# A change to a kernel

A Trainium2 kernel in raw Bass. Each change is traced through the code before it is run; then its result is given, and at the end why.

## The inputs

From the reference program:

~~~python
D_MODEL = 1024
BATCH = 1
SEQ = 256
DEPTH = 1
DEC_BATCH = 1
DEC_SEQ = 1024
PAST_LEN = 128
GLA_HEADS = 4
GLA_DK = 64
GLA_DV = 128
GLA_QK_WIDTH = GLA_HEADS * GLA_DK
GLA_WIDTH = GLA_HEADS * GLA_DV
GLA_GATE_RANK = 16
GLA_GATE_TAU = 16.0
GLA_CHUNK = 64
RWKV_HEAD = 64
RWKV_WIDTH = D_MODEL - GLA_WIDTH
RWKV_HEADS = RWKV_WIDTH // RWKV_HEAD
RWKV_DECAY_RANK = 64
RWKV_AAA_RANK = 64
RWKV_GATE_RANK = 128
RWKV_GN_EPS = 64e-5
MIX_WIDTH = GLA_WIDTH + RWKV_WIDTH
GLA_SPLITS = (GLA_QK_WIDTH, GLA_QK_WIDTH, GLA_WIDTH, GLA_WIDTH, GLA_GATE_RANK, GLA_GATE_RANK)
RWKV_SPLITS = (RWKV_WIDTH, RWKV_WIDTH, RWKV_WIDTH, RWKV_DECAY_RANK, RWKV_DECAY_RANK, RWKV_AAA_RANK, RWKV_GATE_RANK)
GLA_COLS = sum(GLA_SPLITS)
RWKV_COLS = sum(RWKV_SPLITS)
IN_COLS = GLA_COLS + RWKV_COLS
D_FF = 2816
MEM_TOKENS = 256
MEM_HEADS = 4
MEM_HEAD_DIM = D_MODEL // MEM_HEADS
LN_EPS = 1e-5
DEEPNORM_ALPHA = (2.0 * DEPTH) ** 0.25
DEEPNORM_BETA = (8.0 * DEPTH) ** -0.25
~~~

The reference program's inputs, by name, type and shape:

~~~text
x_prompt: float32 [1, 256, 1024]
x_sample: float32 [1, 1024, 1024]
mem_prompt: float32 [1, 256, 1024]
mem_sample: float32 [1, 256, 1024]
ffn1_w_in: float32 [1, 1024, 5632]
ffn1_w_out: float32 [1, 2816, 1024]
ln_ffn1_g: float32 [1, 1024]
ln_ffn1_b: float32 [1, 1024]
mix_w_in: float32 [1, 1024, 3424]
gla_gate_up_fwd: float32 [1, 16, 256]
gla_gate_b_fwd: float32 [1, 256]
gla_gate_up_bwd: float32 [1, 16, 256]
gla_gate_b_bwd: float32 [1, 256]
gla_norm_g: float32 [1, 512]
rwkv_mu_prev: float32 [1, 1856]
rwkv_mu_next: float32 [1, 1856]
rwkv_w0_fwd: float32 [1, 512]
rwkv_w_up_fwd: float32 [1, 64, 512]
rwkv_w0_bwd: float32 [1, 512]
rwkv_w_up_bwd: float32 [1, 64, 512]
rwkv_a0: float32 [1, 512]
rwkv_a_up: float32 [1, 64, 512]
rwkv_g_up: float32 [1, 128, 512]
rwkv_k_k: float32 [1, 512]
rwkv_k_a: float32 [1, 512]
rwkv_r_k: float32 [1, 8, 64]
rwkv_lnx_g: float32 [1, 512]
rwkv_lnx_b: float32 [1, 512]
mix_w_out: float32 [1, 1024, 1024]
ln_mix_g: float32 [1, 1024]
ln_mix_b: float32 [1, 1024]
mem_ln_g: float32 [1, 1024]
mem_ln_b: float32 [1, 1024]
ca_w_q: float32 [1, 1024, 1024]
ca_w_kv: float32 [1, 1024, 2048]
ca_w_o: float32 [1, 1024, 1024]
ln_ca_g: float32 [1, 1024]
ln_ca_b: float32 [1, 1024]
ffn2_w_in: float32 [1, 1024, 5632]
ffn2_w_out: float32 [1, 2816, 1024]
ln_ffn2_g: float32 [1, 1024]
ln_ffn2_b: float32 [1, 1024]
~~~

## The kernel

This version passes the check below. Parts that the changes do not touch are left out, as marked.

~~~python
from contextlib import ExitStack
import numpy as np
import concourse.bass as bass
from concourse import mybir
ALU = mybir.AluOpType
ACT = mybir.ActivationFunctionType
F32 = mybir.dt.float32
F32R = mybir.dt.float32r
U32 = mybir.dt.uint32
P = 128
D = 1024
KT = D // P
T_PROMPT, T_SAMPLE = 256, 1024
T = T_PROMPT + T_SAMPLE
D_FF = 2816
FT = D_FF // P
BANK = 512
TOKEN_CHUNKS = ((0, 512), (512, 512), (1024, 256))
ALPHA = 2.0 ** 0.25
LN_EPS = 1e-5
NT = 256
GLA_DK, GLA_DV, GLA_TAU = 64, 128, 16.0
C = 64
N_CHUNKS = T // C
# ... lines 25 to 28 left out
MIX_TILES = 27
# ... lines 30 to 35 left out
KK_COL, B_COL, PACK = K_COL + C, K_COL + 2 * C, K_COL + 3 * C
MEM_T = 512
VEC_NAMES = ("ln_ffn1_g", "ln_ffn1_b", "ln_mix_g", "ln_mix_b", "mem_ln_g", "mem_ln_b",
             "ln_ca_g", "ln_ca_b", "ln_ffn2_g", "ln_ffn2_b")
VEC = {n: KT * i for i, n in enumerate(VEC_NAMES)}
GLA_B = KT * len(VEC_NAMES)
# ... lines 42 to 47 left out
class Memory:
    def __init__(self, nc, ctx, tag):
        self.nc, self.ctx, self.tag, self.sems = nc, ctx, tag, []
        ctx.callback(self.clear_semaphores)
# ... lines 52 to 55 left out
                def _(sp):
                    for s in self.sems:
                        sp.sem_clear(s)
    def sb(self, name, shape, dt=F32):
        return self.ctx.enter_context(self.nc.sbuf_tensor(f"{self.tag}_{name}", shape, dt))
    def psum(self):
        return self.ctx.enter_context(self.nc.psum_tensor(f"{self.tag}_psum", [P, 8 * BANK], F32))
    def sem(self, name):
# ... lines 64 to 70 stand in the diff
        vec_in, high, low = m.sem("vec_in"), m.sem("high"), m.sem("low")
        block = ctx.enter_context(nc.Block())
        @block.sync
        def _(sp):
# ... lines 75 to 80 stand in the diff
            for k in range(KT):
                act.wait_ge(x_in[k], 16)
                nc.scalar.copy(xh[:, k, :], x32[:, k, :]).then_inc(high, 1)
        @block.vector
        def _(dve):
            for k in range(KT):
                dve.wait_ge(high, k + 1)
# ... lines 88 to 98 stand in the diff
        wo_l = m.sb("wo_l", [P, 2, D], F32R)
        hid = m.sb("hid", [P, T])
        hid_h = m.sb("hid_h", [P, T], F32R)
# ... lines 102 to 108 stand in the diff
        silu_done, hid_done, hid_high, hid_split = m.sem("silu_done"), m.sem("hid_done"), m.sem("hid_high"), m.sem("hid_split")
        added = m.sem("added")
        OUTS = KT * len(TOKEN_CHUNKS)
        WAIT_GROUPS = 4
        PER_GROUP = OUTS // (2 * KT - WAIT_GROUPS)
        block = ctx.enter_context(nc.Block())
        def pairs(engine, step):
            with engine.Fori(0, (FT - 2) // 2) as i:
                for u in (1, 2):
                    step(2 * i + u, u % 2)
# ... lines 119 to 134 stand in the diff
                g, k = n // KT, n % KT
                at, cols = (gate_at, up_at)[g], slice(n * P, (n + 1) * P)
                for j, (w, x) in enumerate(((wi_h, xh), (wi_h, xl), (wi_l, xh))):
                    for c, (t0, tn) in enumerate(TOKEN_CHUNKS):
                        mm = nc.tensor.matmul(ps[:, at + c * BANK:at + c * BANK + tn], w[:, slot, cols], x[:, k, t0:t0 + tn],
# ... lines 140 to 142 left out
            def expand(f, slot, s):
                o, (t0, tn) = s // 3, TOKEN_CHUNKS[s % 3]
                pe.wait_ge(added, OUTS * f + s + 1)
                at = out_at + s % 2 * BANK
# ... lines 147 to 201 left out
        def _(dve):
# ... lines 203 to 208 left out
            def accumulate(f):
                for s in range(OUTS):
                    o, (t0, tn) = s // 3, TOKEN_CHUNKS[s % 3]
                    dve.wait_ge(out_done, OUTS * f + s + 1)
                    at = out_at + s % 2 * BANK
# ... lines 214 to 233 left out
                    step(2 * i + u, u % 2)
# ... lines 235 to 250 stand in the diff
        def steps(engine, step, last=n_tiles):
            step(0, 0, 0, True)
            step(1, 1, 0, True)
            with engine.Fori(1, last // 2) as i:
                step(2 * i, 0, i, False)
                step(2 * i + 1, 1, i, False)
            if last % 2:
# ... lines 258 to 267 stand in the diff
                    sp.dma_start(spill[1], spill[0]).then_inc(spilled, 16)
            steps(sp, move)
            if spill is not None:
                sp.wait_ge(spilled, 16)
        @block.tensor
        def _(pe):
            def product_of(n, u, half, first):
                pe.wait_ge(split, n + 1)
                pe.wait_ge(emptied, n + 1)
                for k in range(KT):
                    for j, (w, x) in enumerate(((w_h, xh), (w_h, xl), (w_l, xh))):
                        for c, (t0, tn) in enumerate(chunks):
                            at = (3 * u + c) * BANK
                            mm = nc.tensor.matmul(ps[:, at:at + tn], w[:, u, k * P:(k + 1) * P], x[:, k, t0:t0 + tn],
                                                  start=(k == 0 and j == 0), stop=(k == KT - 1 and j == 2))
                mm.then_inc(product, 1)
            steps(pe, product_of)
# ... lines 285 to 311 left out
        def _(dve):
            dve.sem_inc(emptied, 2)
            def low_part(n, u, half, first=False):
                dve.wait_ge(high, n + 1)
                nc.vector.tensor_tensor(w_l[:, u, :], raw[:, u, :], w_h[:, u, :], ALU.subtract).then_inc(split, 1)
            def add(n, u, half, first):
                dve.wait_ge(product, n + 1)
                nc.vector.scalar_tensor_tensor(dest[:, n, :], dest[:, n, :], scale, ps[:, 3 * u * BANK:3 * u * BANK + tokens],
                                               ALU.mult, ALU.add).then_inc(emptied, 1)
# ... lines 321 to 323 left out
            if mode == "add":
                low_part(0, 0, 0)
                low_part(1, 1, 0)
                if reload is not None:
                    dve.wait_ge(reloaded, 16)
                steps(dve, step, n_tiles - 2)
                add(n_tiles - 2, n_tiles % 2, (n_tiles - 2) // 2, False)
# ... lines 331 to 337 stand in the diff
        squares = m.sb("squares", [P, 2, KT, NT])
# ... lines 339 to 345 left out
        block = ctx.enter_context(nc.Block())
# ... lines 347 to 405 left out
        def _(act):
            act.wait_ge(const_set, 1)
            def square(s):
# ... lines 409 to 411 left out
                nc.scalar.activation(squares[:, s % 2], acc[:, :, tok(s)], ACT.Square).then_inc(squared, 1)
            square(0)
            for s in range(steps):
# ... lines 415 to 417 left out
                nc.scalar.activation(rstd[:, s % 2, :], var_ps(s), ACT.Sqrt, bias=eps[:]).then_inc(rooted, 1)
# ... lines 419 to 421 left out
                for k in range(HALF):
                    nc.scalar.activation(acc[:, k, tok(s)], acc[:, k, tok(s)], ACT.Identity,
                                         bias=vecs[:, bias + k:bias + k + 1],
                                         scale=vecs[:, gain + k:gain + k + 1]).then_inc(affine_a, 1)
                if out_d is None:
                    act.wait_ge(affine_v, HALF * (s + 1))
# ... lines 428 to 433 stand in the diff
                    pool.wait_ge(high, s + 1)
                    nc.gpsimd.tensor_tensor(xl[:, :, tok(s)], acc[:, :, tok(s)], xh[:, :, tok(s)],
                                            ALU.subtract).then_inc(low, 1)
        else:
            @block.sync
            def _(sp):
                for s in range(steps):
                    sp.wait_ge(affine_a, HALF * (s + 1))
                    sp.wait_ge(affine_v, HALF * (s + 1))
                    sp.dma_start(out_d[:, :, tok(s)], acc[:, :, tok(s)]).then_inc(stored, 16)
                sp.wait_ge(stored, 16 * steps)
def gla_prepare_phase(nc, a, proj_d, vecs, v, q_in, k_in, q_st, k_out, decay, spare, consts_sb):
    with ExitStack() as ctx:
        m = Memory(nc, ctx, "glap")
        q, k = m.sb("q", [P, 2, T]), m.sb("k", [P, 2, T])
# ... lines 449 to 455 stand in the diff
        ps = m.psum()
        loaded, v_loaded, logit = m.sem("loaded"), m.sem("v_loaded"), m.sem("logit")
# ... lines 458 to 461 left out
        block = ctx.enter_context(nc.Block())
        @block.sync
        def _(sp):
            loads = [(low, proj_d[LOW_TILE]), (up, a["gla_up"]), (keep, a["keep"])]
            loads += [(q[:, t], proj_d[Q_TILE + t]) for t in range(2)] + [(k[:, t], proj_d[K_TILE + t]) for t in range(2)]
            for dst, src in loads:
                sp.dma_start(dst if isinstance(dst, bass.AP) else dst[:], src).then_inc(loaded, 16)
            for t in range(4):
                sp.dma_start(v[:, t], proj_d[V_TILE + t]).then_inc(v_loaded, 16)
            sp.dma_start(consts_sb[:], a["consts"]).then_inc(consts_in, 16)
            sp.wait_ge(v_loaded, 64)
            sp.wait_ge(consts_in, 16)
        @block.tensor
        def _(pe):
            pe.wait_ge(loaded, 16 * 7)
            for n, (d, t) in enumerate(units):
                if n >= 2:
                    pe.wait_ge(step_a, 2 * n - 3)
                for c, (t0, tn) in enumerate(TOKEN_CHUNKS):
                    at = (3 * (n % 2) + c) * BANK
                    mm = nc.tensor.matmul(ps[:, at:at + tn], up[:, (2 * d + t) * P:(2 * d + t + 1) * P],
                                          low[:, t0:t0 + tn], start=True, stop=True)
                mm.then_inc(logit, 1)
# ... lines 485 to 535 left out
        def _(pool):
            pool.wait_ge(loaded, 16 * 7)
            for n, (d, t) in enumerate(units):
                e = scratch(n)[3]
                pool.wait_ge(expd, 4 * n + 4)
                nc.gpsimd.tensor_tensor(k_in[d][:, t], k[:, t], e[1], ALU.mult).then_inc(done_p, 1)
                nc.gpsimd.tensor_tensor(k_out[d][:, t], k[:, t], e[3], ALU.mult).then_inc(done_p, 1)
# ... lines 543 to 576 left out
def gla_scan_phase(nc, v, q_in, k_in, q_st, k_out, decay, out, consts):
    with ExitStack() as ctx:
# ... lines 579 to 581 left out
        q_now = per_dir("q_now", [P, 2, C])
        v_now, ko_pair = per_dir("v_now", [P, 4, C]), per_dir("ko_pair", [P, 2, 2, C])
        v_rows, kt_pair = per_dir("v_rows", [P, 2, P]), per_dir("kt_pair", [P, 2, 2, C])
        state = per_dir("state", [P, 2, P])
        mark = m.sb("mark", [P, 2])
# ... lines 587 to 593 stand in the diff
        cleared, out_zeroed = m.sem("cleared"), m.sem("out_zeroed")
        block = ctx.enter_context(nc.Block())
        def sequences(engine, step, start=None):
            for s, (c0, cn) in enumerate(SEQ_CHUNKS):
# ... lines 598 to 600 left out
                with engine.Fori(1, cn) as i:
                    step(i + c0, (i + c0, i * -1 + (c0 + cn - 1)), False)
        @block.gpsimd
        def _(pool):
# ... lines 605 to 620 stand in the diff
        def _(pe):
            def work(n, chunk, first):
# ... lines 623 to 635 stand in the diff
                    pe.wait_ge(staged[d], 3 * n + 3)
                    pe.wait_ge(paired[d], 2 * n + 2)
                    if not first:
                        pe.wait_ge(masked[d], n)
                    for p in range(2):
                        mm = nc.tensor.matmul(bank(d, S_AT)[:, p * C:(p + 1) * C],
                                              k_pair[d][:, p].rearrange("p a t -> p (a t)"), q_now[d][:, p], start=True, stop=True)
                    mm.then_inc(scored[d], 1)
# ... lines 644 to 651 stand in the diff
                    pe.wait_ge(masked[d], n + 1)
                    if first:
                        pe.wait_ge(cleared, 2)
                    else:
                        pe.wait_ge(added[d], n)
                        pe.wait_ge(updated[d], 2 * n)
# ... lines 658 to 662 left out
                    mm.then_inc(outed[d], 1)
            def start(s, c0):
                pe.wait_ge(cleared, 2 * s + 2)
            sequences(pe, work, start)
        @block.scalar
        def _(act):
            def rows(n, chunk, first):
                for d in range(2):
# ... lines 671 to 679 stand in the diff
            dve.wait_ge(zeroed, 2)
            nc.vector.memset(out[:], 0.0).then_inc(out_zeroed, 1)
            dve.wait_ge(out_zeroed, 1)
            def start(s, c0):
                for d in range(2):
                    if s:
                        dve.wait_ge(updated[d], 2 * c0)
                        dve.wait_ge(outed[d], c0)
                    nc.vector.memset(state[d][:], 0.0).then_inc(cleared, 1)
                dve.wait_ge(cleared, 2 * s + 2)
            def work(n, chunk, first):
                for d in range(2):
                    at = bass.ds(chunk[d] * C, C)
                    mask = pair_mask.unsqueeze(1).broadcast_to([P, 2, 2, C])
                    if not first:
                        dve.wait_ge(outed[d], n)
# ... lines 696 to 699 left out
                for d in range(2):
                    dve.wait_ge(scored[d], n + 1)
                    if not first:
                        dve.wait_ge(outed[d], n)
# ... lines 704 to 711 left out
                for d in range(2):
                    dve.wait_ge(outed[d], n + 1)
                    at = bass.ds(chunk[d] * C, C)
                    if not first:
                        dve.wait_ge(added[1 - d], n)
                    nc.vector.tensor_tensor(out[:, :, at], out[:, :, at],
                                            bank(d, O_AT)[:, 0:4 * C].rearrange("p (h t) -> p h t", t=C), ALU.add).then_inc(added[d], 1)
# ... lines 719 to 725 stand in the diff
        m = Memory(nc, ctx, "glaf")
# ... lines 727 to 729 left out
        loaded, squared, summed, logged, rooted, gated, eps_set = m.sem("loaded"), m.sem("squared"), m.sem("summed"), m.sem("logged"), m.sem("rooted"), m.sem("gated"), m.sem("eps_set")
        silued = m.sem("silued")
        block = ctx.enter_context(nc.Block())
        @block.sync
        def _(sp):
            sp.dma_start(g[:], proj_d[G_TILE:G_TILE + 4].rearrange("n p t -> p n t")).then_inc(loaded, 16)
        @block.tensor
        def _(pe):
            for h in range(4):
                pe.wait_ge(squared, h + 1)
                if h >= 2:
                    pe.wait_ge(logged, h - 1)
                for c, (t0, tn) in enumerate(TOKEN_CHUNKS):
                    at = (3 * (h % 2) + c) * BANK
                    mm = nc.tensor.matmul(ps[:, at:at + tn], consts["ones"], sq[:, h, t0:t0 + tn], start=True, stop=True)
                mm.then_inc(summed, 1)
        @block.scalar
        def _(act):
            for h in range(4):
                nc.scalar.activation(sq[:, h], out[:, h], ACT.Square).then_inc(squared, 1)
            act.wait_ge(loaded, 16)
            nc.scalar.activation(g[:], g[:], ACT.Silu).then_inc(silued, 1)
            act.wait_ge(eps_set, 1)
            for h in range(4):
                act.wait_ge(summed, h + 1)
                nc.scalar.activation(rstd[:, h], ps[:, 3 * (h % 2) * BANK:3 * (h % 2) * BANK + T], ACT.Ln,
                                     bias=eps[:], scale=1 / GLA_DV).then_inc(logged, 1)
            for h in range(4):
                act.wait_ge(logged, h + 1)
                nc.scalar.activation(rstd[:, h], rstd[:, h], ACT.Exp, scale=-0.5).then_inc(rooted, 1)
        @block.vector
        def _(dve):
            nc.vector.memset(eps[:], LN_EPS).then_inc(eps_set, 1)
            dve.wait_ge(silued, 1)
            for h in range(4):
                nc.vector.tensor_scalar(g[:, h], g[:, h], vecs[:, GLA_G + h:GLA_G + h + 1], None, ALU.mult).then_inc(gated, 1)
            for h in range(4):
                dve.wait_ge(squared, h + 1)
                dve.wait_ge(gated, 4 + h)
                nc.vector.tensor_tensor(out[:, h], out[:, h], g[:, h], ALU.mult).then_inc(gated, 1)
            for h in range(4):
                dve.wait_ge(gated, 5 + h)
                dve.wait_ge(rooted, h + 1)
                nc.vector.tensor_tensor(out[:, h], out[:, h], rstd[:, h], ALU.mult)
# ... lines 774 to 777 left out
        raw2 = m.sb("raw", [P, 2, 3, T])
# ... lines 779 to 782 left out
        lora, keep = m.sb("lora", [P, 4 * P]), m.sb("keep", [P, T])
# ... lines 784 to 787 left out
        small_in, keep_in, lora_in, loaded = m.sem("small_in"), m.sem("keep_in"), m.sem("lora_in"), [m.sem("loaded0"), m.sem("loaded1")]
# ... lines 789 to 796 left out
        block = ctx.enter_context(nc.Block())
# ... lines 798 to 805 left out
            def load(t):
                for j, tile in enumerate((R_TILE, KR_TILE, VR_TILE)):
                    sp.dma_start(raw2[:, t % 2, j], proj_d[tile + t]).then_inc(loaded[t % 2], 16)
# ... lines 809 to 961 left out
def rwkv_scan_phase(nc, pack_d, out, consts):
    with ExitStack() as ctx:
# ... lines 964 to 969 left out
        a_pair, b_rows, k_rows, v_rows, v_stack = (per_slot(n, s) for n, s in (
            ("a_pair", PAIR), ("b_rows", PAIR), ("k_rows", PAIR), ("v_rows", PAIR), ("v_stack", STACK)))
# ... lines 972 to 978 left out
        bank = lambda d, i: ps[:, (4 * d + i) * BANK:(4 * d + i + 1) * BANK]
        BX, KX, TURN, ST = range(4)
        as_pair = lambda ap: ap.rearrange("p (q h t) -> p q h t", h=2, t=C)
        as_stack = lambda ap: ap[:, 0:4 * C].rearrange("p (q t) -> p q t", t=C)
        both = lambda ap: ap.unsqueeze(2).broadcast_to(PAIR)
        tiles = lambda ap: ap.unsqueeze(1).broadcast_to([P, 4] + list(ap.shape[1:]))
        flat = lambda ap: ap.rearrange("p h t -> p (h t)")
        by_head = lambda ap: ap.rearrange("p (h t) -> p h t", t=C)
        ident, twice_ident = consts["ident"], consts["twice_ident"]
        stack_ident = twice_ident[:, 0:C]
        def mask(name, d, level=0, width=C):
            at = (level * 2 + d) * width
            return consts[name][:, at:at + width]
        each = lambda name: [m_.sem(f"{name}{d}") for d in range(2)]
        loaded, exps, grown_2, a_2, v_2, a_r, b_2, k_2 = (each(n) for n in ("loaded", "exps", "grown_2", "a_2", "v_2", "a_r", "b_2", "k_2"))
        with_b, with_k, masked, turned, rows, stacked = (each(n) for n in ("with_b", "with_k", "masked", "turned", "rows", "stacked"))
# ... lines 995 to 998 left out
        zeroed, out_zeroed = m_.sem("zeroed"), m_.sem("out_zeroed")
        block = ctx.enter_context(nc.Block())
        now = lambda d: slice(1, C + 1) if d == 0 else slice(0, C)
        before = lambda d: slice(0, C) if d == 0 else slice(1, C + 1)
# ... lines 1003 to 1019 left out
        def _(sp):
            def load(m, sample):
                for d in DIRS:
                    after(sp, b_2[d], m, m, 1)
                    after(sp, k_2[d], m, m, 1)
                    after(sp, v_2[d], m, m, 1)
                    sp.dma_start(pack[d][:], pack_d[chunk_of(m, sample)[d]]).then_inc(loaded[d], 16)
            load(0, False)
            steps(sp, lambda n, slot, more, sample, next_sample: load(n + 1, next_sample) if more else None)
# ... lines 1029 to 1196 left out
        def _(dve):
# ... lines 1198 to 1243 left out
            def step(n, slot, more, sample, next_sample):
# ... lines 1245 to 1263 left out
                for d in DIRS:
                    dve.wait_ge(y_done[d], n + 1)
                    after(dve, y_added[1 - d], n, n, 1)
                    at = bass.ds(chunk_of(n, sample)[d] * C, C)
                    nc.vector.tensor_tensor(out[:, :, at], out[:, :, at], as_stack(bank(d, ST)), ALU.add).then_inc(y_added[d], 1)
# ... lines 1269 to 1274 left out
            masks_k(0, 0)
# ... lines 1276 to 1282 stand in the diff
        bonus, gate = m.sb("bonus", [P, 4, T]), m.sb("gate", [P, 4, T])
# ... lines 1284 to 1288 left out
        block = ctx.enter_context(nc.Block())
        @block.sync
# ... lines 1291 to 1296 stand in the diff
                for t0, tn in TOKEN_CHUNKS:
                    mm = nc.tensor.matmul(bank[:, t0:t0 + tn], consts["head_ones"], src[:, t0:t0 + tn], start=True, stop=True)
# ... lines 1299 to 1325 left out
        def _(dve):
            nc.vector.memset(eps[:], RWKV_GN_EPS).then_inc(eps_set, 1)
            for t in range(4):
                dve.wait_ge(summed, t + 1)
                nc.vector.scalar_tensor_tensor(out[:, t], sets[t % 2], -1 / C, out[:, t], ALU.mult, ALU.add).then_inc(centred, 1)
            for t in range(4):
                dve.wait_ge(rooted, t + 1)
                nc.vector.scalar_tensor_tensor(out[:, t], out[:, t], vecs[:, LNX_G + t:LNX_G + t + 1], rstd[:, t],
                                               ALU.mult, ALU.mult).then_inc(scaled, 1)
                dve.wait_ge(scaled, t + 1)
                dve.wait_ge(biased, t + 1)
                nc.vector.tensor_tensor(out[:, t], out[:, t], bonus[:, t], ALU.add).then_inc(raised, 1)
        @block.gpsimd
        def _(pool):
            pool.wait_ge(gate_in, 16)
# ... lines 1341 to 1351 stand in the diff
                nc.scalar.copy(xh[:, k, :], acc[:, k, :]).then_inc(high, 1)
        @block.vector
        def _(dve):
# ... lines 1355 to 1368 stand in the diff
        v_raw = [probs[:].rearrange("p h m -> p (h m)")[:, 0:2 * M], probs[:].rearrange("p h m -> p (h m)")[:, 2 * M:4 * M]]
        S_AT, T_AT, O_AT = 0, 2 * BANK, 4 * BANK
        keys_in, v_in = m.sem("keys_in"), [m.sem("v_in0"), m.sem("v_in1")]
        v_turned, v_set = m.sem("v_turned"), m.sem("v_set")
        staged, scored, topped, negated, expd, inverted, normed = (
            m.sem(n) for n in ("staged", "scored", "topped", "negated", "expd", "inverted", "normed"))
        turned, t_set, outed, high, low = (m.sem(n) for n in ("turned", "t_set", "outed", "high", "low"))
        block = ctx.enter_context(nc.Block())
        heads = lambda ap: ap.rearrange("p (h m) -> p h m", h=HEADS)
        N, N0 = T // P, T_PROMPT // P
        def tiles(engine, begin, end):
# ... lines 1380 to 1383 left out
            with engine.Fori(N0, N - 1) as n:
                begin(n + 1, 1, False)
                end(n, 1, False)
# ... lines 1387 to 1392 stand in the diff
                    sp.wait_ge(v_turned, j - 1)
                sp.dma_start(v_raw[j % 2], kv_d[KT + j]).then_inc(v_in[j % 2], 16)
        @block.gpsimd
        def _(pool):
            def stage(n, s, first):
                if not first:
                    pool.wait_ge(scored, n)
                nc.gpsimd.tensor_copy(q_now[:], q[:, :, bass.ds(n * P, P)]).then_inc(staged, 1)
# ... lines 1401 to 1406 stand in the diff
                    pe.wait_ge(v_set, j - 1)
                for i in range(4):
                    mm = nc.tensor.transpose(ps[:, j % 2 * BANK + i * P:j % 2 * BANK + (i + 1) * P], v_raw[j % 2][:, i * P:(i + 1) * P], ident)
# ... lines 1410 to 1412 left out
            def score(n, s, first):
                pe.wait_ge(staged, n + 1)
# ... lines 1415 to 1420 left out
                mm.then_inc(scored, 1)
            def answer(n, s, first):
# ... lines 1423 to 1425 left out
                for h in range(HEADS):
                    for j in range(2):
                        at = T_AT + (2 * h + j) * P
# ... lines 1429 to 1469 left out
        def _(dve):
            def softmax(n, s, first):
                dve.wait_ge(scored, n + 1)
                nc.vector.tensor_reduce(top[:], heads(ps[:, S_AT:S_AT + 2 * BANK]), mybir.AxisListType.X, ALU.max).then_inc(topped, 1)
# ... lines 1474 to 1478 left out
                nc.vector.tensor_tensor(probs[:], probs[:], inverse[:].unsqueeze(2).broadcast_to([P, HEADS, M]), ALU.mult).then_inc(normed, 1)
            def low_part(n, s, first):
                dve.wait_ge(high, n + 1)
                at = bass.ds(n * P, P)
# ... lines 1483 to 1506 stand in the diff
        consts["pair"] = consts["pair"].rearrange("p (a t) -> p a t", t=C)
        with ExitStack() as ctx:
            m = Memory(nc, ctx, "gla")
            v = m.sb("v", [P, 4, T])
# ... lines 1511 to 1522 stand in the diff
    pack_d = nc.dram_tensor("pack", (N_CHUNKS, P, 4, PACK), F32, kind="Internal").ap()
    side_d = nc.dram_tensor("side", (2, P, 4, T), F32, kind="Internal").ap()
    kv_d = nc.dram_tensor("kv", (2 * KT, P, MEM_T), F32, kind="Internal").ap()
    with ExitStack() as ctx:
        m = Memory(nc, ctx, "main")
        vecs = m.sb("vecs", [P, a["vecs"].shape[1]])
        mean_ones = m.sb("mean_ones", [P, P])
        acc = m.sb("acc", [P, KT, T])
        set_ones(nc, mean_ones)
# ... lines 1532 to 1569 stand in the diff
        @block.vector
        def _(dve):
            nc.vector.memset(ones[:], 1.0 / D)
def constant_table():
# ... lines 1574 to 1578 left out
    before = [s < tok, s > tok]
# ... lines 1580 to 1583 left out
    parts = {"ident": np.eye(P), "pair": pair, "ones": np.ones((P, P)), "head_ones": own @ own.T, "twice_ident": np.tile(s == tok, (1, 2)),
# ... lines 1585 to 1588 left out
CONST = {}
for _name, _value in constant_table().items():
    CONST[_name] = (sum(w for _, w in CONST.values()), _value.shape[1])
# ... lines 1592 to 1627 left out
    out["mix_w_in"] = output_tiles(np.concatenate([q, k, v, gg, r, kr, vr, wdf, wdb, ad, gdf, gdb, pad, gd], 1))
# ... lines 1629 to 1633 left out
    out["keep"] = np.tile((np.arange(T) % C != 0).astype(np.float32), (P, 1))
# ... lines 1635 to 1641 left out
    out_d = nc.dram_tensor("y_dram", (P, KT, T), F32, kind="ExternalOutput").ap()
# ... lines 1643 to 1646 left out
~~~

## The check

Each version is built for the chip and then run in the instruction-level simulator with its race detector on. The run must end, and the outputs must be finite and agree with the reference within bounds. A version can fail by a data race, a semaphore race, a deadlock, NaN or inf, wrong values, a read of memory that it has not written, or a refusal by the build. The simulator fills memory that was never written with NaN and refuses most reads of bytes that still belong to an earlier tile.

## Change 1, to the kernel above

~~~diff
--- before.py
+++ after.py
@@ -64,7 +64,24 @@
         s = self.ctx.enter_context(self.nc.semaphore(f"{self.tag}_{name}"))
         self.sems.append(s)
         return s
-def load_phase(nc, x_d, vec_d, x32, xh, xl, vecs):
+class LinearWeights:
+    def __init__(self, nc, ctx, tag, w_d):
+        m = Memory(nc, ctx, tag + "_w")
+        self.tiles, self.raw = w_d, m.sb("raw", [P, 2, KT * P])
+        self.loaded = [m.sem(f"loaded{u}") for u in range(2)]
+    def start(self, engine):
+        for u in range(2):
+            engine.dma_start(self.raw[:, u, :], self.tiles[u]).then_inc(self.loaded[u], 16)
+class FfnWeights:
+    def __init__(self, nc, ctx, tag, w_in_d, w_out_d):
+        m = Memory(nc, ctx, tag + "_w")
+        self.w_in, self.w_out = w_in_d, w_out_d
+        self.raw_in, self.raw_out = m.sb("raw_in", [P, 2 * KT * P]), m.sb("raw_out", [P, D])
+        self.in_loaded, self.out_loaded = m.sem("in_loaded"), m.sem("out_loaded")
+    def start(self, engine):
+        engine.dma_start(self.raw_in[:], self.w_in[0]).then_inc(self.in_loaded, 16)
+        engine.dma_start(self.raw_out[:], self.w_out[0]).then_inc(self.out_loaded, 16)
+def load_phase(nc, x_d, vec_d, x32, xh, xl, vecs, weights):
     with ExitStack() as ctx:
         m = Memory(nc, ctx, "load")
         x_in = [m.sem(f"x_in{k}") for k in range(KT)]
@@ -75,6 +92,7 @@
             for k in range(KT):
                 sp.dma_start(x32[:, k, :], x_d[:, k, :]).then_inc(x_in[k], 16)
             sp.dma_start(vecs[:], vec_d).then_inc(vec_in, 16)
+            weights.start(sp)
             sp.wait_ge(vec_in, 16)
         @block.scalar
         def _(act):
@@ -88,11 +106,10 @@
                 nc.vector.tensor_tensor(xl[:, k, :], x32[:, k, :], xh[:, k, :], ALU.subtract).then_inc(low, 1)
                 dve.wait_ge(low, k + 1)
                 nc.vector.tensor_scalar(x32[:, k, :], x32[:, k, :], 2 * ALPHA, None, ALU.mult)
-def ffn_phase(nc, tag, w_in_d, w_out_d, xh, xl, acc):
+def ffn_phase(nc, tag, weights, xh, xl, acc):
     with ExitStack() as ctx:
         m = Memory(nc, ctx, tag)
-        raw_in = m.sb("raw_in", [P, 2 * KT * P])
-        raw_out = m.sb("raw_out", [P, D])
+        raw_in, raw_out, in_loaded, out_loaded = weights.raw_in, weights.raw_out, weights.in_loaded, weights.out_loaded
         wi_h = m.sb("wi_h", [P, 2, 2 * KT * P], F32R)
         wi_l = m.sb("wi_l", [P, 2, 2 * KT * P], F32R)
         wo_h = m.sb("wo_h", [P, 2, D], F32R)
@@ -102,7 +119,6 @@
         hid_l = m.sb("hid_l", [P, T], F32R)
         ps = m.psum()
         gate_at, up_at, out_at = 0, 3 * BANK, 6 * BANK
-        in_loaded, out_loaded = m.sem("in_loaded"), m.sem("out_loaded")
         wi_high, wi_split = m.sem("wi_high"), m.sem("wi_split")
         wo_high, wo_split = m.sem("wo_high"), m.sem("wo_split")
         gate_done, up_done, out_done = m.sem("gate_done"), m.sem("up_done"), m.sem("out_done")
@@ -119,16 +135,11 @@
             step(FT - 1, (FT - 1) % 2)
         @block.sync
         def _(sp):
-            def load(f, first=False):
-                if not first:
-                    sp.wait_ge(wi_split, f)
-                sp.dma_start(raw_in[:], w_in_d[f]).then_inc(in_loaded, 16)
-                if not first:
-                    sp.wait_ge(wo_split, f)
-                sp.dma_start(raw_out[:], w_out_d[f]).then_inc(out_loaded, 16)
-            load(0, first=True)
             with sp.Fori(1, FT) as f:
-                load(f)
+                sp.wait_ge(wi_split, f)
+                sp.dma_start(raw_in[:], weights.w_in[f]).then_inc(in_loaded, 16)
+                sp.wait_ge(wo_split, f)
+                sp.dma_start(raw_out[:], weights.w_out[f]).then_inc(out_loaded, 16)
         @block.tensor
         def _(pe):
             def project(f, slot, n):
@@ -235,16 +246,16 @@
             step(FT - 1, (FT - 1) % 2, last=True)
             hidden(FT - 1)
             accumulate(FT - 1)
-def linear_phase(nc, tag, w_d, n_tiles, xh, xl, chunks, mode, dest, spill=None, reload=None, scale=1.0):
+def linear_phase(nc, tag, weights, n_tiles, xh, xl, chunks, mode, dest, spill=None, reload=None, scale=1.0,
+                 started=True):
     tokens = sum(n for _, n in chunks)
     with ExitStack() as ctx:
         m = Memory(nc, ctx, tag)
-        raw = m.sb("raw", [P, 2, KT * P])
+        raw, loaded, w_d = weights.raw, weights.loaded, weights.tiles
         w_h = m.sb("w_h", [P, 2, KT * P], F32R)
         w_l = m.sb("w_l", [P, 2, KT * P], F32R)
         stage = m.sb("stage", [P, 2, tokens]) if mode == "store" else None
         ps = m.psum()
-        loaded = [m.sem(f"loaded{u}") for u in range(2)]
         high, split, product, emptied = m.sem("high"), m.sem("split"), m.sem("product"), m.sem("emptied")
         stored, spilled, reloaded = [m.sem(f"stored{u}") for u in range(2)], m.sem("spilled"), m.sem("reloaded")
         block = ctx.enter_context(nc.Block())
@@ -258,10 +269,12 @@
                 step(last - 1, 0, last // 2, False)
         @block.sync
         def _(sp):
+            if not started:
+                weights.start(sp)
             def move(n, u, half, first):
                 if not first:
                     sp.wait_ge(split, n - 1)
-                sp.dma_start(raw[:, u, :], w_d[n]).then_inc(loaded[u], 16)
+                    sp.dma_start(raw[:, u, :], w_d[n]).then_inc(loaded[u], 16)
                 if reload is not None and first and u == 1:
                     sp.dma_start(dest[:], reload).then_inc(reloaded, 16)
                 if spill is not None and first and u == 1:
@@ -331,7 +344,7 @@
                 add(n_tiles - 1, (n_tiles - 1) % 2, (n_tiles - 1) // 2, False)
             else:
                 steps(dve, low_part)
-def norm_phase(nc, tag, acc, ones, vecs, gain, bias, tokens=T, scale=1.0, xh=None, xl=None, after=1.0, out_d=None):
+def norm_phase(nc, tag, acc, ones, vecs, gain, bias, tokens=T, scale=1.0, xh=None, xl=None, after=1.0, out_d=None, weights=None):
     steps = tokens // NT
     with ExitStack() as ctx:
         m = Memory(nc, ctx, tag)
@@ -428,6 +441,9 @@
                     act.wait_ge(affine_a, HALF * (s + 1))
                     nc.scalar.copy(xh[:, :, tok(s)], acc[:, :, tok(s)]).then_inc(high, 1)
         if out_d is None:
+            @block.sync
+            def _(sp):
+                weights.start(sp)
             @block.gpsimd
             def _(pool):
                 for s in range(steps - 1):
@@ -449,7 +465,7 @@
         low = m.sb("low", [P, T])
         up = m.sb("up", [P, 4 * P])
         keep = m.sb("keep", [P, T])
-        slots = [[m.sb(n, [P, T])[:] for n in ("b1", "b2", "run", "e0", "e1")], spare]
+        slots = [[m.sb("b1", [P, T])[:], m.sb("b2", [P, T])[:]] + spare[0:3], spare[3:8]]
         def scratch(n):
             b1, b2, run, e0, e1 = slots[n % 2]
             return b1, b2, run, (e0, e1, run, b2)
@@ -587,7 +603,7 @@
         ps = m.psum()
         ident, pair_mask = consts["ident"], consts["pair"]
         bank = lambda d, i: ps[:, (4 * d + i) * BANK:(4 * d + i + 1) * BANK]
-        V_AT, K_AT, S_AT, O_AT = range(4)
+        TURN, KV, S_AT, O_AT = range(4)
         each = lambda name: [m.sem(f"{name}{d}") for d in range(2)]
         zeroed, paired, staged, turned_v, turned_k, rows_v, rows_k = m.sem("zeroed"), each("paired"), each("staged"), each("turned_v"), each("turned_k"), each("rows_v"), each("rows_k")
         scored, masked, outed, added, taken, updated = each("scored"), each("masked"), each("outed"), each("added"), each("taken"), each("updated")
@@ -605,16 +621,18 @@
             for d in range(2):
                 nc.gpsimd.memset(s_pair[d][:], 0.0).then_inc(zeroed, 1)
             def stage(n, chunk, first):
+                mask = pair_mask.unsqueeze(1).broadcast_to([P, 2, 2, C])
                 for d in range(2):
                     at = bass.ds(chunk[d] * C, C)
-                    mask = pair_mask.unsqueeze(1).broadcast_to([P, 2, 2, C])
                     if not first:
                         pool.wait_ge(rows_k[d], n)
                     nc.gpsimd.tensor_copy(v_now[d][:], v[:, :, at]).then_inc(staged[d], 1)
                     nc.gpsimd.tensor_tensor(ko_pair[d][:], k_out[d][:, :, at].unsqueeze(2).broadcast_to([P, 2, 2, C]),
                                             mask, ALU.mult).then_inc(staged[d], 1)
+                for d in range(2):
+                    at = bass.ds(chunk[d] * C, C)
                     if not first:
-                        pool.wait_ge(outed[d], n)
+                        pool.wait_ge(scored[d], n)
                     nc.gpsimd.tensor_copy(q_now[d][:], q_in[d][:, :, at]).then_inc(staged[d], 1)
             sequences(pool, stage)
         @block.tensor
@@ -623,13 +641,14 @@
                 for d in range(2):
                     pe.wait_ge(staged[d], 3 * n + 2)
                     if not first:
-                        pe.wait_ge(updated[d], 2 * n)
+                        pe.wait_ge(rows_v[d], n)
+                        pe.wait_ge(rows_k[d], n)
                     for p in range(2):
-                        mm = nc.tensor.transpose(bank(d, V_AT)[:, p * P:(p + 1) * P],
+                        mm = nc.tensor.transpose(bank(d, TURN)[:, p * P:(p + 1) * P],
                                                  v_now[d][:, 2 * p:2 * p + 2].rearrange("p a t -> p (a t)"), ident)
                     mm.then_inc(turned_v[d], 1)
                     for p in range(2):
-                        mm = nc.tensor.transpose(bank(d, K_AT)[:, p * P:(p + 1) * P],
+                        mm = nc.tensor.transpose(bank(d, TURN)[:, (2 + p) * P:(3 + p) * P],
                                                  ko_pair[d][:, p].rearrange("p a t -> p (a t)"), ident)
                     mm.then_inc(turned_k[d], 1)
                 for d in range(2):
@@ -644,8 +663,10 @@
                 for d in range(2):
                     pe.wait_ge(rows_v[d], n + 1)
                     pe.wait_ge(rows_k[d], n + 1)
+                    if not first:
+                        pe.wait_ge(updated[d], 2 * n)
                     for p in range(2):
-                        mm = nc.tensor.matmul(bank(d, V_AT)[:, p * P:(p + 1) * P],
+                        mm = nc.tensor.matmul(bank(d, KV)[:, p * P:(p + 1) * P],
                                               kt_pair[d][:, p].rearrange("p a t -> p (a t)"), v_rows[d][:, p], start=True, stop=True)
                     mm.then_inc(taken[d], 1)
                 for d in range(2):
@@ -671,9 +692,9 @@
                     act.wait_ge(turned_v[d], n + 1)
                     if not first:
                         act.wait_ge(outed[d], n)
-                    nc.scalar.copy(v_rows[d][:], bank(d, V_AT)[:, 0:2 * P].rearrange("p (q e) -> p q e", e=P)).then_inc(rows_v[d], 1)
+                    nc.scalar.copy(v_rows[d][:], bank(d, TURN)[:, 0:2 * P].rearrange("p (q e) -> p q e", e=P)).then_inc(rows_v[d], 1)
                     act.wait_ge(turned_k[d], n + 1)
-                    nc.scalar.copy(kt_pair[d][:], bank(d, K_AT)[:, 0:2 * P].rearrange("p (q h e) -> p q h e", h=2, e=C)).then_inc(rows_k[d], 1)
+                    nc.scalar.copy(kt_pair[d][:], bank(d, TURN)[:, 2 * P:4 * P].rearrange("p (q h e) -> p q h e", h=2, e=C)).then_inc(rows_k[d], 1)
             sequences(act, rows)
         @block.vector
         def _(dve):
@@ -719,7 +740,7 @@
                     dve.wait_ge(taken[d], n + 1)
                     for p in range(2):
                         nc.vector.scalar_tensor_tensor(state[d][:, p], state[d][:, p], decay[d][:, p, bass.ds(chunk[d], 1)],
-                                                       bank(d, V_AT)[:, p * P:(p + 1) * P], ALU.mult, ALU.add).then_inc(updated[d], 1)
+                                                       bank(d, KV)[:, p * P:(p + 1) * P], ALU.mult, ALU.add).then_inc(updated[d], 1)
             sequences(dve, work, start)
 def gla_finish_phase(nc, proj_d, vecs, out, consts):
     with ExitStack() as ctx:
@@ -1276,7 +1297,7 @@
             for level in range(1, LEVELS):
                 invert(0, level)
             steps(dve, step)
-def rwkv_finish_phase(nc, vecs, out, bonus_d, gate_d, consts):
+def rwkv_finish_phase(nc, vecs, out, bonus_d, gate_d, consts, mem, mem_d, mem_in):
     with ExitStack() as ctx:
         m = Memory(nc, ctx, "rwf")
         sq, rstd, eps = m.sb("sq", [P, 4, T]), m.sb("rstd", [P, 4, T]), m.sb("eps", [P, 1])
@@ -1291,6 +1312,8 @@
         def _(sp):
             sp.dma_start(bonus[:], bonus_d).then_inc(bonus_in, 16)
             sp.dma_start(gate[:], gate_d).then_inc(gate_in, 16)
+            sp.dma_start(mem[:], mem_d).then_inc(mem_in, 16)
+            sp.wait_ge(mem_in, 16)
         @block.tensor
         def _(pe):
             def head_sums(bank, src):
@@ -1341,11 +1364,14 @@
             for t in range(4):
                 pool.wait_ge(raised, t + 1)
                 nc.gpsimd.tensor_tensor(out[:, t], out[:, t], gate[:, t], ALU.mult)
-def split_phase(nc, acc, xh, xl):
+def split_phase(nc, acc, xh, xl, weights):
     with ExitStack() as ctx:
         m = Memory(nc, ctx, "split")
         high = m.sem("high")
         block = ctx.enter_context(nc.Block())
+        @block.sync
+        def _(sp):
+            weights.start(sp)
         @block.scalar
         def _(act):
             for k in range(KT):
@@ -1355,14 +1381,15 @@
             for k in range(KT):
                 dve.wait_ge(high, k + 1)
                 nc.vector.tensor_tensor(xl[:, k, :], acc[:, k, :], xh[:, k, :], ALU.subtract)
-def attention_phase(nc, q, kv_d, xh, xl, ident):
+def attention_phase(nc, q, kv_d, xh, xl, ident_d):
     HEADS, M = 4, 256
     SCALE = 256.0 ** -0.5
     with ExitStack() as ctx:
         m = Memory(nc, ctx, "attn")
         keys = m.sb("keys", [P, KT, 2 * M])
         values = m.sb("values", [P, 4, D])
-        q_now = m.sb("q_now", [P, KT, P])
+        q_now, ident_sb, ident_in = m.sb("q_now", [P, KT, P]), m.sb("ident", [P, P]), m.sem("ident_in")
+        ident = ident_sb[:]
         probs, probs_t = m.sb("probs", [P, HEADS, M]), m.sb("probs_t", [P, 2 * HEADS, P])
         top, neg, total, inverse = (m.sb(n, [P, HEADS]) for n in ("top", "neg", "total", "inverse"))
         ps = m.psum()
@@ -1387,6 +1414,7 @@
             end(N - 1, 1, False)
         @block.sync
         def _(sp):
+            sp.dma_start(ident, ident_d).then_inc(ident_in, 16)
             sp.dma_start(keys[:], kv_d[0:KT].rearrange("n p m -> p n m")).then_inc(keys_in, 16)
             for j in range(KT):
                 if j >= 2:
@@ -1401,6 +1429,7 @@
             tiles(pool, stage, lambda n, s, first: None)
         @block.tensor
         def _(pe):
+            pe.wait_ge(ident_in, 16)
             for j in range(KT):
                 pe.wait_ge(v_in[j % 2], 16 * (j // 2 + 1))
                 if j >= 2:
@@ -1483,24 +1512,14 @@
                 nc.vector.tensor_tensor(xl[:, :, at], ps[:, O_AT:O_AT + 2 * BANK].rearrange("p (o t) -> p o t", t=P), xh[:, :, at],
                                         ALU.subtract).then_inc(low, 1)
             tiles(dve, softmax, low_part)
-def memory_phases(nc, a, vecs, kv_d):
+def memory_phases(nc, a, vecs, kv_d, mem, ones):
     with ExitStack() as ctx:
         m = Memory(nc, ctx, "mem")
-        mem, mh, ml = m.sb("mem", [P, KT, MEM_T]), m.sb("mh", [P, KT, MEM_T], F32R), m.sb("ml", [P, KT, MEM_T], F32R)
-        ones = m.sb("ones", [P, P])
-        with ExitStack() as c2:
-            loaded = Memory(nc, c2, "memload").sem("loaded")
-            block = c2.enter_context(nc.Block())
-            @block.sync
-            def _(sp):
-                sp.dma_start(mem[:], a["mem"]).then_inc(loaded, 16)
-                sp.wait_ge(loaded, 16)
-            @block.vector
-            def _(dve):
-                nc.vector.memset(ones[:], 1.0 / D)
-        norm_phase(nc, "memln", mem, ones, vecs, VEC["mem_ln_g"], VEC["mem_ln_b"], tokens=MEM_T, xh=mh, xl=ml)
-        linear_phase(nc, "kv", a["ca_w_kv"], 2 * KT, mh, ml, ((0, MEM_T),), "store", kv_d)
-def mix_phases(nc, a, proj_d, pack_d, side_d, vecs, mix_o, mix_y):
+        mh, ml = m.sb("h", [P, KT, MEM_T], F32R), m.sb("l", [P, KT, MEM_T], F32R)
+        weights = LinearWeights(nc, ctx, "kv", a["ca_w_kv"])
+        norm_phase(nc, "memln", mem, ones, vecs, VEC["mem_ln_g"], VEC["mem_ln_b"], tokens=MEM_T, xh=mh, xl=ml, weights=weights)
+        linear_phase(nc, "kv", weights, 2 * KT, mh, ml, ((0, MEM_T),), "store", kv_d)
+def mix_phases(nc, a, proj_d, pack_d, side_d, vecs, mix_o, mix_y, mem, mem_in):
     with ExitStack() as mixing:
         const_sb = Memory(nc, mixing, "mix").sb("consts", [P, a["consts"].shape[1]])
         consts = {n: const_sb[:, at:at + w] for n, (at, w) in CONST.items()}
@@ -1511,12 +1530,12 @@
             q_in, k_in, q_st, k_out = ([m.sb(f"{n}{d}", [P, 2, T]) for d in range(2)] for n in ("q_in", "k_in", "q_st", "k_out"))
             decay = [m.sb(f"decay{d}", [P, 2, N_CHUNKS]) for d in range(2)]
             gla_prepare_phase(nc, a, proj_d, vecs, v, q_in, k_in, q_st, k_out, decay,
-                              [mix_o[:, j] for j in range(4)] + [mix_y[:, 0]], const_sb)
+                              [o[:, j] for o in (mix_o, mix_y) for j in range(4)], const_sb)
             gla_scan_phase(nc, v, q_in, k_in, q_st, k_out, decay, mix_o, consts)
         gla_finish_phase(nc, proj_d, vecs, mix_o, consts)
         rwkv_prepare_phase(nc, a, proj_d, pack_d, vecs, side_d[0], side_d[1], consts)
         rwkv_scan_phase(nc, pack_d, mix_y, consts)
-        rwkv_finish_phase(nc, vecs, mix_y, side_d[0], side_d[1], consts)
+        rwkv_finish_phase(nc, vecs, mix_y, side_d[0], side_d[1], consts, mem, a["mem"], mem_in)
 def build(nc, a, out_d):
     proj_d = nc.dram_tensor("proj", (MIX_TILES, P, T), F32, kind="Internal").ap()
     resid_d = nc.dram_tensor("resid", (P, KT, T), F32, kind="Internal").ap()
@@ -1532,38 +1551,41 @@
         with ExitStack() as parts:
             mp = Memory(nc, parts, "x1")
             xh, xl = mp.sb("xh", [P, KT, T], F32R), mp.sb("xl", [P, KT, T], F32R)
-            load_phase(nc, a["x"], a["vecs"], acc, xh, xl, vecs)
-            ffn_phase(nc, "ffn1", a["ffn1_w_in"], a["ffn1_w_out"], xh, xl, acc)
-            norm_phase(nc, "ln1", acc, mean_ones, vecs, VEC["ln_ffn1_g"], VEC["ln_ffn1_b"], scale=0.5, xh=xh, xl=xl)
-            linear_phase(nc, "mixin", a["mix_w_in"], MIX_TILES, xh, xl, TOKEN_CHUNKS, "store", proj_d, spill=(acc[:], resid_d))
-        mix_phases(nc, a, proj_d, pack_d, side_d, vecs, acc[:, 0:4], acc[:, 4:8])
-        memory_phases(nc, a, vecs, kv_d)
+            with ExitStack() as hold:
+                weights = FfnWeights(nc, hold, "ffn1", a["ffn1_w_in"], a["ffn1_w_out"])
+                load_phase(nc, a["x"], a["vecs"], acc, xh, xl, vecs, weights)
+                ffn_phase(nc, "ffn1", weights, xh, xl, acc)
+            weights = LinearWeights(nc, parts, "mixin", a["mix_w_in"])
+            norm_phase(nc, "ln1", acc, mean_ones, vecs, VEC["ln_ffn1_g"], VEC["ln_ffn1_b"], scale=0.5, xh=xh, xl=xl, weights=weights)
+            linear_phase(nc, "mixin", weights, MIX_TILES, xh, xl, TOKEN_CHUNKS, "store", proj_d, spill=(acc[:], resid_d))
+        with ExitStack() as hold:
+            mm = Memory(nc, hold, "memory")
+            mem, mem_in = mm.sb("tokens", [P, KT, MEM_T]), mm.sem("in")
+            mix_phases(nc, a, proj_d, pack_d, side_d, vecs, acc[:, 0:4], acc[:, 4:8], mem, mem_in)
+            memory_phases(nc, a, vecs, kv_d, mem, mean_ones)
         with ExitStack() as parts:
             mp = Memory(nc, parts, "x2")
             xh, xl = mp.sb("xh", [P, KT, T], F32R), mp.sb("xl", [P, KT, T], F32R)
-            split_phase(nc, acc, xh, xl)
-            linear_phase(nc, "mixout", a["mix_w_out"], KT, xh, xl, TOKEN_CHUNKS, "add", acc, reload=resid_d, scale=ALPHA)
-            norm_phase(nc, "ln2", acc, mean_ones, vecs, VEC["ln_mix_g"], VEC["ln_mix_b"], xh=xh, xl=xl)
+            with ExitStack() as hold:
+                weights = LinearWeights(nc, hold, "mixout", a["mix_w_out"])
+                split_phase(nc, acc, xh, xl, weights)
+                linear_phase(nc, "mixout", weights, KT, xh, xl, TOKEN_CHUNKS, "add", acc, reload=resid_d, scale=ALPHA)
             with ExitStack() as queries:
-                mq = Memory(nc, queries, "attq")
-                ident = mq.sb("ident", [P, P])
-                q = mq.sb("q", [P, KT, T])
-                load_ident(nc, a, ident)
-                linear_phase(nc, "wq", a["ca_w_q"], KT, xh, xl, TOKEN_CHUNKS, "keep", q)
-                attention_phase(nc, q, kv_d, xh, xl, ident[:])
-            linear_phase(nc, "wo", a["ca_w_o"], KT, xh, xl, TOKEN_CHUNKS, "add", acc, scale=ALPHA)
-            norm_phase(nc, "ln3", acc, mean_ones, vecs, VEC["ln_ca_g"], VEC["ln_ca_b"], xh=xh, xl=xl, after=2 * ALPHA)
-            ffn_phase(nc, "ffn2", a["ffn2_w_in"], a["ffn2_w_out"], xh, xl, acc)
+                q = Memory(nc, queries, "attq").sb("q", [P, KT, T])
+                with ExitStack() as hold:
+                    weights = LinearWeights(nc, hold, "wq", a["ca_w_q"])
+                    norm_phase(nc, "ln2", acc, mean_ones, vecs, VEC["ln_mix_g"], VEC["ln_mix_b"], xh=xh, xl=xl, weights=weights)
+                    linear_phase(nc, "wq", weights, KT, xh, xl, TOKEN_CHUNKS, "keep", q)
+                at, width = CONST["ident"]
+                attention_phase(nc, q, kv_d, xh, xl, a["consts"][:, at:at + width])
+            with ExitStack() as hold:
+                weights = LinearWeights(nc, hold, "wo", a["ca_w_o"])
+                linear_phase(nc, "wo", weights, KT, xh, xl, TOKEN_CHUNKS, "add", acc, scale=ALPHA, started=False)
+            with ExitStack() as hold:
+                weights = FfnWeights(nc, hold, "ffn2", a["ffn2_w_in"], a["ffn2_w_out"])
+                norm_phase(nc, "ln3", acc, mean_ones, vecs, VEC["ln_ca_g"], VEC["ln_ca_b"], xh=xh, xl=xl, after=2 * ALPHA, weights=weights)
+                ffn_phase(nc, "ffn2", weights, xh, xl, acc)
             norm_phase(nc, "ln4", acc, mean_ones, vecs, VEC["ln_ffn2_g"], VEC["ln_ffn2_b"], scale=0.5, out_d=out_d)
-def load_ident(nc, a, ident):
-    with ExitStack() as ctx:
-        loaded = Memory(nc, ctx, "ident").sem("loaded")
-        block = ctx.enter_context(nc.Block())
-        at, w = CONST["ident"]
-        @block.sync
-        def _(sp):
-            sp.dma_start(ident[:], a["consts"][:, at:at + w]).then_inc(loaded, 16)
-            sp.wait_ge(loaded, 16)
 def set_ones(nc, ones):
     with ExitStack() as ctx:
         block = ctx.enter_context(nc.Block())
~~~

### Trace

1. The hunks in order.
   - New `LinearWeights` and `FfnWeights` own the raw tiles and their load semaphores; `load_phase` starts the FFN loads.
   - `ffn_phase` drops its first load and keeps `Fori(1, FT)`.
   - `linear_phase` takes `raw`, `loaded`, `w_d` from `weights` and issues a DMA only when `not first`.
   - `norm_phase` and `split_phase` gain a sync block calling `weights.start(sp)`.
   - `gla_prepare_phase` takes scratch from eight `spare` rows.
   - `gla_scan_phase`: banks become TURN, KV, S_AT, O_AT; pool staging is split in two loops; PE and ACT waits move.
   - `rwkv_finish_phase` loads `mem`.
   - `attention_phase` loads its own identity with `ident_in`.
   - `memory_phases`, `mix_phases`, `build` are rewired; `load_ident` goes.

2. FFN loads. `start` adds 16 to `in_loaded` and to `out_loaded` for f=0. The loop then waits `wi_split >= 1` at f=1, `>= 11` at f=11 and `>= 21` at f=21, FT being 2816/128=22. That makes 22 increments of 16, as before. Are the semaphores cleared too early? Their Memory belongs to `hold`, which closes after `ffn_phase`, while `load_phase` clears only its own list. This closes.

3. Linear loads. `start` fills n=0 into u=0 and n=1 into u=1. Trips n=0,1 have first=True and issue nothing. Trip n=2 waits `split >= 1` and loads u=0, bringing `loaded[0]` to 32; for 27 tiles the last is n=26, which waits `split >= 25`. For "wo", `started=False` issues both inside the block. The count per slot is unchanged. Every caller with `xh` now passes `weights`; ln4 has `out_d`, so it takes the other branch.

4. Space. Keeping `mem` through the mix phases costs 8*512*4=16384 bytes per partition. GLA prepare gives up three [P,T] tiles, 15360 bytes, so its net growth is 1024. The printed tiles there are: acc 40960, mem 16384, v 20480, eight q/k tensors 81920, decay 320, q and k 20480, low 5120, up 2048, keep 5120, b1 and b2 10240, together 203072. The widths of `consts` and `vecs` are left out, so the total cannot be formed against the limit of about 208 KiB. For ln2 beside `q`: acc, xh, xl 122880, q 40960, raw 8192, squares 16384 make 188416, with room left.

5. Scratch. `spare[0:3]` is mix_o rows 0..2 and `spare[3:8]` is mix_o row 3 with mix_y rows 0..3. Do the two slots overlap, or hold live residual? The rows are disjoint, and acc was stored by `spill`, with `sp.wait_ge(spilled, 16)` before the mixin block ends. The scan zeroes `out` with `memset` in a later block. This closes.

6. `mem` and identity. The `mem` DMA is followed by `sp.wait_ge(mem_in, 16)`, so its bytes land before `memln`. `mean_ones` replaces a local tile filled with 1.0/D; `set_ones` writes the same `1.0 / D`. PE starts with `pe.wait_ge(ident_in, 16)` before its transposes. This closes.

7. GLA staging. Counts per d per chunk stay three: v_now and ko_pair give 3n+1 and 3n+2, q_now gives 3n+3. With n=0, PE waits 2 then 3; with n=5, 17 then 18; with n=19, 59 then 60. v_now and ko_pair are rewritten after `rows_k[d] >= n`, which follows the transposes that read them. q_now now waits `scored[d] >= n`, the completion of the printed score matmul. The output matmul's operands are left out, so whether it also reads q_now cannot be settled.

8. Bank KV. The state matmul is preceded by `pe.wait_ge(updated[d], 2 * n)` when not first, and DVE reads KV after `taken[d] >= n + 1`. The two alternate. `kt_pair` is rewritten after `outed[d] >= n`, and on PE that matmul follows the `taken` one. This closes.

9. Bank TURN. For d=0 it is bank 0: v goes to columns 0..255, and k to columns (2+p)*128, that is 256..511. Four blocks of 128 fp32 fill exactly 2048 bytes, so v and k turns share one bank over all 128 partitions. Across chunks, PE waits `rows_v[d] >= n` and `rows_k[d] >= n`, so chunk n cannot overwrite unread rows of chunk n-1.

10. Within a chunk, what separates ACT's read of v from PE's write of k? PE issues two v transposes, the second with `.then_inc(turned_v[d], 1)`, and then two k transposes with no wait between. ACT does `act.wait_ge(turned_v[d], n + 1)` and copies `bank(d, TURN)[:, 0:2 * P]`. At n=0, d=0, `turned_v` reaches 1 when the second v transpose completes; ACT may then read bank 0 while the k transposes write columns 256..511 of bank 0. `turned_k` is awaited only before the second copy, after the first has been issued.

11. Could another wait close it? The `outed[d] >= n` wait for n>=1 concerns the previous chunk, and `staged >= 3n+2` precedes all four transposes. At a middle trip n=9 ACT waits `turned_v >= 10` and again nothing holds back the k writes; at n=19 it waits for 20, likewise. In the old layout these were banks V_AT and K_AT, so the same order touched separate banks. The Trainium skill's PSUM page states that a TensorE write and a ScalarE read in one bank and quadrant at once collide even at disjoint columns, and that guarding must be by bank, not address. The finding stands: two engines reach one bank unordered.

12. Weighing. The load handover, scratch, `mem` and identity close; the unformed space total and the unseen output matmul are open but carry no shown fault. The TURN conflict recurs for both directions on all 20 chunks, with the k transposes directly behind the increment that releases ACT. The forecast is a PSUM bank conflict in `gla_scan_phase`; a detector that looked only at byte overlap would let it through.

Verdict before the run: it fails with a data race (chance of passing: 24 in 100).

### Result

The version failed with a data race.

~~~text
PsumBankConflict: PSUM bank conflict (core 0): Activation READ(glas_psum) and the earlier PE WRITE(glas_psum) both use PSUM bank 0, partitions 0-31, and nothing orders them: the earlier instruction is PE instruction #6792 and engine Activation is only synchronized with PE instructions through #6790.
Prior Instruction I-2963 :  PE Matmult out=[dt.float32@glas_psum_set+384:[[4096, 128], [1, 128]]] in=[dt.float32@mix_consts_set:[[2048, 128], [1, 128]], dt.float32@glas_ko_pair0_set+128:[[256, 128], [1, 128]]] start_tensor_calc=True stop_tensor_calc=True is_transpose=True tile_size=(128, 128) tile_position=(0, 0)  update:S[glas_turned_k0]++1
Current Instruction I-3191 : ACT TensorCopy wait:S[glas_turned_v0]>=1 out=[dt.float32@glas_v_rows0_set:[[256, 128], [1, 256]]] in=[dt.float32@glas_psum_set:[[4096, 128], [1, 256]]]  update:S[glas_rows_v0]++1
~~~

## Trying a fix

Step 10 found this fault. ACT's I-3191 waits only `glas_turned_v0` >= 1, so it is ordered through PE #6790, while I-2963 is the k transpose #6792 into the same bank 0. Both ACT copies must wait for `turned_k`; no other printed bank repeats it.

~~~diff
--- before.py
+++ after.py
@@ -691,8 +691,8 @@
                 for d in range(2):
                     act.wait_ge(turned_v[d], n + 1)
+                    act.wait_ge(turned_k[d], n + 1)
                     if not first:
                         act.wait_ge(outed[d], n)
                     nc.scalar.copy(v_rows[d][:], bank(d, TURN)[:, 0:2 * P].rearrange("p (q e) -> p q e", e=P)).then_inc(rows_v[d], 1)
-                    act.wait_ge(turned_k[d], n + 1)
                     nc.scalar.copy(kt_pair[d][:], bank(d, TURN)[:, 2 * P:4 * P].rearrange("p (q h e) -> p q h e", h=2, e=C)).then_inc(rows_k[d], 1)
             sequences(act, rows)
~~~

With `turned_k[d] >= n + 1` ahead of both copies, all four transposes of a direction have ended before ACT reads TURN, and the next chunk's transposes already wait for `rows_v` and `rows_k`. No count changes, and the k transposes need nothing from the held copy, so no cycle of waits arises. What remains is a fault hidden in later phases or in the left-out output matmul, if it reads `q_now`; that risk looks small. Chance of passing: 86 in 100.

The patched version passed the check.

The run confirms the moved `turned_k` wait; it was not run on a chip. The patch cures the fault. It gives up the overlap of the first ACT copy with the k transposes, which the bank rule forbids, and keeps the shared TURN bank. "Both ACT copies must wait for `turned_k`" is too strong: PE could instead wait for `rows_v[d] >= n + 1` before the k transposes. "no other printed bank repeats it" is false of the physical banks: for d=1 `TURN` is bank 4, where the same order repeats the fault, and the patch moves the wait for both directions. The other hunks are not proven singly.

## Why change 1 failed

The deciding rule comes from the message and the Trainium skill's PSUM page: a TensorE write and a ScalarE read must be kept apart by bank and quadrant, not by address. Before the change V_AT and K_AT were separate banks, so the same early increment was harmless.

On a chip the overlap would be harmful: that page reports an error and mostly wrong data for colliding readers (this kernel: not run on a chip).

The trace in hindsight. The forecast was right, and steps 10 and 11 decided it. Step 4 is false where it says "The printed tiles there are ... together 203072": it leaves out `mean_ones`, [P, P] in F32, 512 bytes, so those printed tiles come to 203584. The total remained unformable on the page, and the run shows that the build found space. Step 7 left open whether an unprinted output matmul reads `q_now`; the patched version keeps `pool.wait_ge(scored[d], n)`, so the check does not object to it. Step 1 is false where it says "PE and ACT waits move": the ACT hunk of the change alters only banks and columns, and the waits that change in that phase are those of PE and Pool. The words "issues a DMA only when `not first`" in step 1 and "issue nothing" in step 3 hold only for the weight loads in `move`: its trip n=1 still issues the `reload` or `spill` DMA where one is given.

To carry over. When a change puts two PSUM results of one engine into the same bank, check that each reader on another engine is ordered against every write to that bank in the same quadrant, even where the columns are disjoint: either the reader waits for the last write, or the later write waits until the reader has ended.
